# A change to a kernel

A Trainium2 kernel in raw Bass. Each change is traced through the code before it is run; then its result is given, and at the end why.

## The inputs

From the reference program:

~~~python
D_MODEL = 1024
BATCH = 1
SEQ = 256
DEPTH = 2
CHUNK = 64
HEAD_DIM = 64
D_POOL = D_MODEL // 4
POOL_WINDOWS = (2, 4, 8, 16)
N_POOL_GROUPS = len(POOL_WINDOWS)
POOL_GROUP = D_POOL // N_POOL_GROUPS
D_CHUNK = 3 * D_MODEL // 8
N_CHUNK_HEADS = D_CHUNK // HEAD_DIM
LEFT_CHUNKS = 8
BAND = (LEFT_CHUNKS + 1) * CHUNK
REL_CLIP = 128
D_SB = D_MODEL - D_POOL - D_CHUNK
N_SB_HEADS = D_SB // HEAD_DIM
SB_BLOCK = 128
D_IN = D_POOL + 3 * D_CHUNK + 3 * D_SB
D_FF = ((8 * D_MODEL // 3 + 127) // 128) * 128
N_EXPERTS = 8
TOP_K = 2
D_FF_EXPERT = D_FF
N_DENSE = (DEPTH + 1) // 2
N_MOE = DEPTH // 2
ALPHA = (2.0 * DEPTH) ** 0.25
BETA = (8.0 * DEPTH) ** -0.25
LN_EPS = 1e-5
RMS_EPS = 1e-6
NEG_INF = -1e30
DEPTH_2 = 4
N_MIXERS = 3
ROT_DIM = HEAD_DIM // 4
ROPE_THETA = 500000.0
NORM_EPS = 1e-6
D_FF_2 = 4 * D_MODEL
DIFF_HEADS = D_MODEL // (2 * HEAD_DIM)
DIFF_QK_WIDTH = DIFF_HEADS * 2 * HEAD_DIM
DIFF_V_DIM = 2 * HEAD_DIM
DENSE_Q_BLOCK = 128
MOBA_BLOCK = 256
def setup_inputs(seed=0):
    out = dict(first_inputs(seed))
    for name, value in second_inputs(seed + 1).items():
        if name != "x":
            out[name + "_2"] = value
    return out
def setup_inputs(seed=0):
    import zlib
    import numpy as np
    out = dict(_drawn_inputs(seed))
    spreads = {}
    factors = {'pool_scale': 3.129,
     'mlp_norm_g_2': 3.296,
     'diff_lam_q2_2': 4.708,
     'diff_subln_g_2': 3.842,
     'swa_b_in_2': 26.092,
     'swa_sinks_2': 18.114,
     'final_norm_g_2': 7.827}
    for name, (base, spread) in spreads.items():
        noise = np.random.default_rng([zlib.crc32(name.encode()), seed]).standard_normal(out[name].shape)
        drawn = base * np.exp(spread * noise) if base else spread * noise
        out[name] = __import__('jax').numpy.asarray(drawn.astype(out[name].dtype))
    for name, factor in factors.items():
        out[name] = (out[name] * factor).astype(out[name].dtype)
    return out
~~~

## The kernel

This version passes the check below. Parts that the changes do not touch are left out, as marked.

~~~python
import math
from contextlib import ExitStack
import concourse.bass as bass
from concourse import mybir
F32 = mybir.dt.float32
F32R = mybir.dt.float32r
I32 = mybir.dt.int32
U32 = mybir.dt.uint32
ALU = mybir.AluOpType
ACT = mybir.ActivationFunctionType
AX = mybir.AxisListType
P = 128
S, D = 256, 1024
# ... lines 14 to 23 left out
REL = 257
REVW = 384
HYB, DIFF, MOBA, SWA = range(4)
KIND = [HYB, HYB, DIFF, MOBA, SWA, DIFF]
NL = len(KIND)
NSOFT = {HYB: 6, DIFF: 16, MOBA: 16, SWA: 16}
NSTICK = {HYB: 6, DIFF: 0, MOBA: 0, SWA: 0}
VW = {HYB: 64, DIFF: 128, MOBA: 64, SWA: 64}
OGRP = {HYB: 3, DIFF: 2, MOBA: 4, SWA: 4}
# ... lines 33 to 35 left out
CHUNKS = {HYB: [(c * 512, 512) for c in range(5)],
          DIFF: [(0, 512), (1024, 512), (512, 512), (1536, 512), (2048, 512), (2560, 512)],
          MOBA: [(0, 512), (1024, 512), (512, 512), (1536, 512), (2048, 512), (2560, 512)],
# ... lines 39 to 45 stand in the diff
def before(per_layer):
    return [sum(per_layer[:l]) for l in range(len(per_layer) + 1)]
EV0 = before([2 * len(CHUNKS[k]) for k in KIND])
# ... lines 49 to 52 left out
ROPE0 = before([len(ROPES[k]) for k in KIND])
NAT = {HYB: 1, DIFF: 2, MOBA: 2, SWA: 2}
GRP0 = before([0 if l == 1 else len(WIDTHS[KIND[l]]) - NAT[KIND[l]] for l in range(NL)])
STEP0 = before([0 if l == 1 else 4 for l in range(NL)])
NORMED0 = before([{HYB: 6, DIFF: 8}.get(k, 0) for k in KIND])
NAT0 = before([0 if l == 1 else 2 * NAT[KIND[l]] for l in range(NL)])
ROOTS = [w for l in range(NL) for w in (
    [4, 2, 1, 1, 1, 1] if KIND[l] == HYB else [1, 1] + [2] * (8 * (KIND[l] == DIFF)) + [1, 1])] + [1, 1]
def proj_at(l, c, t):
    return EV0[l] + (2 * t + c if c < 2 else 2 * c + t) + 1
class Plan:
    def __init__(self):
# ... lines 65 to 67 left out
        self.proj, self.out, self.gate, self.up, self.down = [], [], [], [], []
        for l in range(NL):
# ... lines 70 to 73 left out
            gate, up, down = {}, {}, {}
            g0 = GRP0[l]
            if l == 1:
                n = N_EXP * NG
                def rise(kind, at, g):
                    at[g] = self.take(WIDTHS[HYB][g % NG] // 256, (kind, g + 1))
                for g in range(n + 2):
                    if g < n:
                        rise("gate_a", gate, g)
                        rise("up_a", up, g)
# ... lines 84 to 101 left out
    def take(self, n, last=None):
# ... lines 103 to 113 left out
PLAN = Plan()
# ... lines 115 to 128 left out
def build(nc, A, out, bias_scratch):
    with ExitStack() as ctx:
        def sb(name, shape, dt=F32, scope=ctx):
            return scope.enter_context(nc.sbuf_tensor(name, shape, dt))
        def sem(name):
            return ctx.enter_context(nc.semaphore(name))
# ... lines 135 to 137 left out
        whi = [sb(f"whi{s}", [P, 2048], F32R) for s in range(NH)]
# ... lines 139 to 173 left out
        minus = sb("minus", [P, P], F32R)
        with ExitStack() as mix:
# ... lines 176 to 200 stand in the diff
        with ExitStack() as ffn:
            sg = sb("sg", [P, 1024], scope=ffn)
            h_f = sb("h_f", [P, 1024], scope=ffn)
            h_hi = sb("h_hi", [P, 2, 1024], F32R, scope=ffn)
            h_lo = sb("h_lo", [P, 2, 1024], F32R, scope=ffn)
        with ExitStack() as moe_scope:
            e_sg = sb("e_sg", [P, 2, 512], scope=moe_scope)
            e_hf = sb("e_hf", [P, 2, 512], scope=moe_scope)
            e_hi = sb("e_hi", [P, 2, 2, 512], F32R, scope=moe_scope)
            e_lo = sb("e_lo", [P, 2, 2, 512], F32R, scope=moe_scope)
            xn_hi = sb("xn_hi", [P, NT, D], F32R, scope=moe_scope)
            xn_lo = sb("xn_lo", [P, NT, D], F32R, scope=moe_scope)
            iota = sb("iota", [P, S], scope=moe_scope)
            perm = sb("perm", [P, 2, NT, S], F32R, scope=moe_scope)
            perm_t = sb("perm_t", [P, 2, NT, S], F32R, scope=moe_scope)
            odd_hi = sb("odd_hi", [P, KT, S], F32R, scope=moe_scope)
            odd_lo = sb("odd_lo", [P, KT, S], F32R, scope=moe_scope)
        bank = [ctx.enter_context(nc.psum_tensor(f"bank{i}", [P, 512], F32)) for i in range(8)]
# ... lines 219 to 242 left out
        got = {n: sem(f"{n}_loaded") for n in names}
        rel_done, rel_stored = sem("rel_reversed"), sem("rel_stored")
# ... lines 245 to 248 left out
        proj_done, proj_ev = sem("proj_done"), sem("proj_evacuated")
# ... lines 250 to 252 left out
        rope_done, late_rope_done = sem("rope_done"), sem("late_rope_done")
# ... lines 254 to 304 left out
        def step_units(l, s):
            return PLAN.gate[l][0] if KIND[l] == HYB and s % 2 == 0 else PLAN.up[l][0 if KIND[l] == HYB else s % 2]
# ... lines 307 to 322 left out
        def last_units(l):
            n = len(WIDTHS[KIND[l]])
            return PLAN.down[l][n - 2] + PLAN.down[l][n - 1]
        def late_parts(l):
            return 4 * LATE[KIND[l]]
# ... lines 328 to 335 stand in the diff
            g = (HEAD0[l] + j) // 2
            return g, g if turn_bank(l, j) is turn_bank(l, j - 2) else g - 1
        def head_qk(l, j):
            return qk[j % 2 * HD:(j % 2 + 1) * HD, (HEAD0[l] + j) // 2 % 4]
        def pt_bank(l, j):
            return bank[4 if j + 3 <= late_parts(l) else 4 + j % 2]
        def head_cols(l, j):
# ... lines 343 to 345 left out
            if k == DIFF:
                return j * HD, D + j * HD, 2 * D + (j // 2) * 2 * HD
            if k == MOBA:
                return j * HD, D + j * HD, 2 * D + j * HD
            return j * HD, D + (j // 8) * HD, D + 2 * HD + (j // 8) * HD
        def pair_cols(l, j):
# ... lines 352 to 354 left out
            return q, TWICE + j // 8 * P if KIND[l] == SWA else k
# ... lines 356 to 358 left out
        def rotate(engine, link, parts, tmp_at):
            at, todo = 0, []
            for h0, n in parts:
# ... lines 362 to 378 left out
        def _(sp):
# ... lines 380 to 410 left out
            def small():
                sp.dma_start(rel_in[:], A["rel_bias"].rearrange("l h n -> (l h) n")).then_inc(got["rel"], 16)
                sp.dma_start(pool_scale[:], A["pool_scale"].partition_broadcast(P)).then_inc(got["pool_scale"], 16)
                sp.dma_start(pos_i[:], A["positions_2"][0].rearrange("(t p) -> p t", p=P),
                             allow_slow_non_contiguous=True).then_inc(got["pos"], 16)
                for i, n in enumerate(("diff_lam_q1_2", "diff_lam_k1_2", "diff_lam_q2_2", "diff_lam_k2_2")):
                    sp.dma_start(lam_in[:, i], A[n].partition_broadcast(P)).then_inc(got["lam"], 16)
                sp.dma_start(subg[:], A["diff_subln_g_2"].partition_broadcast(P)).then_inc(got["subg"], 16)
                sp.dma_start(router_w[:], A["moe_router"][0].rearrange("(k p) e -> p k e", p=P)).then_inc(
                    got["router"], 16)
                sp.dma_start(sinks[:], A["swa_sinks_2"][0].partition_broadcast(P)).then_inc(got["sinks"], 16)
            def load_toeplitz(l):
                sp.dma_start(toep[:], bass.AP(bias_scratch.tensor, l * 6 * REVW,
                                              [[1, P], [REVW, 6], [1, S]])).then_inc(got["toep"], 16)
            def load_pool_m():
                sp.dma_start(pool_m[:], A["pool_m"]).then_inc(got["pool_m"], 16)
            def load_dense(l):
# ... lines 428 to 433 left out
                for g in range(len(ws) + 1):
                    if g < len(ws):
                        if k == HYB:
                            load_cols(PLAN.gate[l][g], A["ffn_wg"][0], g * 512, ws[g])
                        load_cols(PLAN.up[l][g], wu, g * 512, ws[g])
                    if g:
                        load_rows(PLAN.down[l][g - 1], wd, (g - 1) * 512)
                    if g == 2:
                        load_gains(2 if k == HYB else 1)
            def load_experts():
                def gate(g):
                    load_cols(PLAN.gate[1][g], A["moe_wg"][0][g // NG], g % NG * 512, WIDTHS[HYB][g % NG])
                def up(g):
                    load_cols(PLAN.up[1][g], A["moe_wu"][0][g // NG], g % NG * 512, WIDTHS[HYB][g % NG])
                n = N_EXP * NG
                for g in range(n + 2):
                    if g < n:
                        gate(g)
                        if g == 0:
                            sp.wait_ge(normed, NORMED0[2])
                            sp.dma_start(iota[:], A["iota"]).then_inc(got["iota"], 16)
                        up(g)
                    if g == 1:
                        load_gains(3)
                    if g >= 2:
                        load_rows(PLAN.down[1][g - 2], A["moe_wd"][0][(g - 2) // NG], (g - 2) % NG * 512)
            load_x(0)
            for l in range(NL):
                for c, (col, width) in enumerate(CHUNKS[KIND[l]]):
# ... lines 463 to 465 left out
                    if l == 0 and c == 1:
                        load_pool_m()
                        sp.dma_start(pool_w[:], A["pool_w"].rearrange("l g c d -> c l g d")).then_inc(
                            got["pool_w"], 16)
                    if l == 0 and c == 2:
                        sp.dma_start(cst[:, P:], A["cst"][:, P:]).then_inc(cst_loaded, 16)
# ... lines 472 to 478 stand in the diff
                            sp.wait_ge(normed, NORMED0[2])
                            sp.dma_start(swa_bias, A["swa_b_in_2"][0].partition_broadcast(P)).then_inc(
                                got["swa_bias"], 16)
                if l == 0:
                    sp.wait_ge(rel_done, 2)
                    sp.dma_start(bias_scratch, rel_rev[:]).then_inc(rel_stored, 16)
# ... lines 485 to 496 left out
        def _(pool):
# ... lines 498 to 507 left out
            def stick_masks(l):
                for h in range(NSTICK[KIND[l]]):
# ... lines 510 to 515 left out
                    pool.tensor_tensor(zm[:, b % 2], zs[:, b % 2], cst[:, C_STRICTNEG:C_STRICTNEG + 384],
# ... lines 517 to 522 left out
            for l in range(NL):
                if KIND[l] != HYB:
                    roots(2)
                if KIND[l] == SWA:
                    pool.wait_ge(rope_sin, 1)
                    pool.wait_ge(proj_ev, EV0[l + 1])
                    rotate(pool, link, [(8, 8)], late_tmp).then_inc(late_rope_done, 1)
                stick_masks(l)
                roots({HYB: 5, DIFF: 10}.get(KIND[l], 2))
            roots(2)
        @block.tensor
        def _(pe):
            pe.wait_ge(ident_loaded, 16)
            def turn(q, t):
                if q == 0:
                    pe.wait_ge(x_loaded[t], 16)
                else:
                    pe.wait_ge(nat_ready, 2 * (2 * (q // 3) - (q % 3 == 0)) + t + 1)
                for kq in range(2):
                    for k in range(4):
                        mm = pe.transpose(bank[2 * t + kq][:, k * P:(k + 1) * P],
                                          source(q)[:, t, (4 * kq + k) * P:(4 * kq + k + 1) * P], ident)
                    mm.then_inc(turned, 1)
            def turn_mixed(l, s):
                if KIND[l] in (MOBA, SWA):
# ... lines 548 to 551 left out
                    t, k = (s, i) if s < 2 else (i // 2, 2 * s + i % 2)
                    mm = pe.transpose(bank[(2, 3, 0, 1)[s]][:, i * P:(i + 1) * P], y[:, t, k * P:(k + 1) * P], ident)
                mm.then_inc(turned, 1)
# ... lines 555 to 561 stand in the diff
                        c = (2 * gp + g) * HD
                        for t in range(NT):
                            mm = pe.matmul(bank[gp][0:HD, g * S:(g + 1) * S], h_mix[:, t, c:c + HD],
                                           pool_m[:, t, 2 * gp + g, :], start=(t == 0), stop=(t == NT - 1))
                    mm.then_inc(pool_done, 1)
            def pool_map(l):
                pe.wait_ge(got["pool_w"], 16)
# ... lines 569 to 574 left out
            def project_part(l, c, j, t):
                units, width = PLAN.proj[l][c], CHUNKS[KIND[l]][c][1]
                u, k1 = units[j], 2048 // width
                hi, lo = as_k(whi[u % NH], k1), as_k(wlo[u % NR], k1)
                for k in range(k1):
# ... lines 580 to 582 left out
                    for i, (a, b) in enumerate(((xt_hi, hi), (xt_lo, hi), (xt_hi, lo))):
# ... lines 584 to 587 left out
                elif t == NT - 1:
                    mm.then_inc(used[u % NR], 1)
            def project(l):
                def tile(c, t, j):
                    if c == 0 and j == 0:
                        pe.wait_ge(t_lo, 12 * l + 2 * t + 2)
                    if c >= 2 and j == 0:
                        old = {(0, 0): (0, 0), (0, 1): (1, 0), (1, 0): (0, 1), (1, 1): (1, 1)}[c % 2, t]
                        pe.wait_ge(proj_ev, proj_at(l, *old) if c < 4 else proj_at(l, c - 2, t))
                    project_part(l, c, j, t)
                n = [len(PLAN.proj[l][c]) for c in range(2)]
                for t in range(NT):
                    for j in range(n[0]):
                        tile(0, t, j)
                    for j in range(n[1]):
                        if t == 0 and j == n[1] - 1:
                            turn(3 * l, 1)
# ... lines 605 to 613 left out
            def project_late(l, p):
                c, j, t = late_part(l, p)
                if p >= 4 and j == 0:
                    pe.wait_ge(proj_ev, proj_at(l, c - 1, t))
                project_part(l, c, j, t)
            def fold_rows(u, a_hi, a_lo, k, kk, t, begin, end):
                hi, lo = as_rows(whi[u % NH]), as_rows(wlo[u % NR])
                if t == 0:
                    split_ready(u, kk)
                for i, (a, b) in enumerate(((a_hi, hi), (a_lo, hi), (a_hi, lo))):
                    for half in range(2):
                        mm = pe.matmul(bank[4 + 2 * t + half][:, :], a[:, k, t * P:(t + 1) * P],
                                       b[:, kk, half * 512:(half + 1) * 512],
                                       start=begin and i == 0, stop=end and i == 2)
# ... lines 628 to 630 left out
            def fold(units, g, first, between=None):
                a_hi, a_lo = hidden(g)
                for j, u in enumerate(units):
                    if j and between is not None:
                        between()
                    for t in range(NT):
                        for kk in range(2):
                            mm = fold_rows(u, a_hi, a_lo, 2 * j + kk, kk, t, first and j == 0 and kk == 0, False)
                    mm.then_inc(used[u % NR], 1)
            def turn_in_last(q, t, n, units, kk, turn_at):
                if t == 1 and n == units - 1 and kk == turn_at and q < 3 * NL:
# ... lines 642 to 656 stand in the diff
                if KIND[l] == HYB:
                    rows(1, 0)
                    turn_mixed(l, 2)
                    turn_mixed(l, 3)
                    rows(0, 1)
                else:
# ... lines 663 to 672 stand in the diff
                units = last_units(l)
                for t in range(NT):
                    for n, u in enumerate(units):
# ... lines 676 to 678 left out
                        for kk in range(2):
                            turn_in_last(3 * l + 3, t, n, len(units), kk, int(KIND[l] == HYB))
                            end = n == len(units) - 1 and kk == 1
                            mm = fold_rows(u, *hidden(g), 2 * (n % 2) + kk, kk, t, False, end)
                        if t == 1:
                            mm.then_inc(used[u % NR], 1)
                        elif end:
                            mm.then_inc(acc_done, 1)
            def rise(units, b, done):
                n = len(units)
                k1 = KT // n
                for j, u in enumerate(units):
                    split_ready(u, 1)
                    hi, lo = as_k(whi[u % NH], k1), as_k(wlo[u % NR], k1)
                    for f in range(2 * n):
                        for k in range(k1):
                            kx = j * k1 + k
                            for i, (a, w) in enumerate(((xt_hi, hi), (xt_lo, hi), (xt_hi, lo))):
# ... lines 697 to 701 left out
            def step(l, s, units):
                t, all_units = s // 2, step_units(l, s)
                for j in units:
                    u = all_units[j]
                    hi, lo = as_k(whi[u % NH], 4), as_k(wlo[u % NR], 4)
                    for k in range(4):
# ... lines 708 to 710 left out
                        for i, (a, b) in enumerate(((xt_hi, hi), (xt_lo, hi), (xt_hi, lo))):
# ... lines 712 to 815 left out
            def matmuls(e, t, u, j, n, b, ahead=()):
                x_hi, x_lo = tokens(e)
                k1, width = KT // n, 256 * n
                hi, lo = as_k(whi[u % NH], k1), as_k(wlo[u % NR], k1)
# ... lines 820 to 829 left out
            def gate_of(e, wide, i):
# ... lines 831 to 836 left out
                for j, u in enumerate(units):
                    last = j == len(units) - 1
# ... lines 839 to 845 left out
                    mm.then_inc(gate_a if last else used[u % NR], 1)
            def up_of(e, wide, i):
# ... lines 848 to 852 left out
                for j, u in enumerate(units):
                    last = j == len(units) - 1
# ... lines 855 to 861 left out
                    mm.then_inc(up_a if last else used[u % NR], 1)
# ... lines 863 to 881 left out
            def fold_hidden(e, wide, i):
# ... lines 883 to 887 left out
                for j, u in enumerate(units):
                    hi, lo = as_rows(whi[u % NH]), as_rows(wlo[u % NR])
# ... lines 890 to 967 left out
            def moe():
                router(0)
                turn(5, 1)
# ... lines 971 to 999 left out
            def soft_heads(l):
                kind = KIND[l]
                n, dv, og, late = NSOFT[kind], VW[kind], OGRP[kind], late_parts(l)
                for i in range(n + 4):
                    if i == 0:
                        if kind == HYB:
# ... lines 1006 to 1019 stand in the diff
                    elif i == 8 and kind != HYB:
# ... lines 1021 to 1026 stand in the diff
                        pe.wait_ge(qk_ready, g // 2 + 1)
                        if g >= 2:
                            pe.wait_ge(z_read, g - 1)
                        b = bank[g % 2]
                        q = head_qk(l, j)
                        plain = kind != HYB
                        pe.matmul(b[:, 0:P], q[:, 0:P], q[:, 2 * P:3 * P], start=True, stop=plain)
                        if not plain:
                            pe.wait_ge(got["toep"], 16 * (l + 1))
                            pe.matmul(b[:, 0:P], flip8, toep[:, j, P:2 * P], start=False, stop=True)
                        mm = pe.matmul(b[:, P:3 * P], q[:, P:2 * P], q[:, 2 * P:4 * P], start=True, stop=plain)
# ... lines 1038 to 1044 stand in the diff
                        s = SOFT0[l] + j
                        pe.wait_ge(p_ready, s + 1)
                        if s:
                            pe.wait_ge(pt_ready, s if i <= late + 2 else s - 1)
                        for m in range(3):
                            mm = pe.transpose(pt_bank(l, j)[:, m * P:(m + 1) * P],
                                              z[:, s % 4, m * P:(m + 1) * P], ident)
                        mm.then_inc(pt_done, 1)
# ... lines 1053 to 1058 stand in the diff
                        for s in range(2):
                            turn_mixed(l, s)
            def values(l, j, w, dv, og, order, vcol):
# ... lines 1062 to 1125 left out
        def _(act):
# ... lines 1127 to 1131 left out
            def hi(u, halves=None):
                if u >= NU:
                    return
                if u >= NH:
                    wait_used(act, u - NH)
# ... lines 1137 to 1140 left out
                if halves is None:
                    act.activation(whi[u % NH][:, :], raw[u % NR][:, :], ACT.Copy).then_inc(hi_ready[u % NR], 2)
                else:
                    for half in halves:
                        h = slice(half * 1024, (half + 1) * 1024)
                        act.activation(whi[u % NH][:, h], raw[u % NR][:, h], ACT.Copy).then_inc(hi_ready[u % NR], 1)
            def after(units):
                for u in units:
                    hi(u + NH)
            def turn(q, t):
                for kq in range(2):
                    n = 2 * t + kq
                    act.wait_ge(turned, 4 * q + n + 1)
                    act.activation(xt_hi[:, 4 * kq:4 * kq + 4, t * P:(t + 1) * P],
                                   bank[n][:, :].rearrange("p (k s) -> p k s", k=4), ACT.Copy).then_inc(t_hi, 1)
# ... lines 1156 to 1167 left out
            def evacuate(l, c, t):
                if KIND[l] != SWA:
                    col, width = CHUNKS[KIND[l]][c]
                    act.wait_ge(proj_done, proj_at(l, c, t))
                    act.activation(h_of(l)[:, t, col:col + width], proj_bank(l, c, t)[:, 0:width],
                                   ACT.Copy).then_inc(proj_ev, 1)
# ... lines 1174 to 1194 left out
            def soft_heads(l):
                kind = KIND[l]
# ... lines 1197 to 1225 left out
            def stick_heads(l):
# ... lines 1227 to 1232 left out
                for p in range(0, n, 2):
# ... lines 1234 to 1241 left out
                    act.activation(es[:], es[:], ACT.Exp, scale=-1.0).then_inc(achain, 1)
# ... lines 1243 to 1247 left out
                    for h in (p, p + 1):
# ... lines 1249 to 1251 left out
                        act.activation(es[:, b % 2], es[:, b % 2], ACT.Ln, bias=cst[:, C_ONECOL:C_ONECOL + 1]).then_inc(
# ... lines 1253 to 1261 left out
            def step(l, s):
                act.wait_ge(step_done, STEP0[l] + s + 1)
                hyb = KIND[l] == HYB
                place = sg[:, s // 2 * 512:(s // 2 + 1) * 512] if hyb else nat_place(l, s % 2, s // 2)
                act.activation(place, step_bank(l, s)[:, :], ACT.Silu if hyb else ACT.Relu).then_inc(step_act, 1)
            def dense(l):
# ... lines 1268 to 1280 left out
                else:
# ... lines 1282 to 1287 left out
                    after(PLAN.down[l][0])
                for g in range(NAT[k], n):
                    gate, up = PLAN.gate[l].get(g, []), PLAN.up[l][g]
                    fn, done, b = (ACT.Silu, gate_done, 0) if k == HYB else (ACT.Relu, up_done, 2 * (g % 2))
                    after(gate if k == HYB else up[:-1])
# ... lines 1293 to 1295 left out
                    elif k == HYB:
                        act.wait_ge(step_mid, NAT0[l] + 2)
                    for i in range(len(up)):
                        ins = act.activation(sg[:, i * 512:(i + 1) * 512], bank[b + i][:, :], fn)
# ... lines 1300 to 1313 stand in the diff
                def take_tokens(e, g):
                    act.wait_ge(gathered, e * 8 + (g + 1))
# ... lines 1316 to 1336 left out
                def split_b(g):
# ... lines 1338 to 1340 left out
                    if g >= 2:
                        wait_used(act, PLAN.down[1][g - 2][-1])
# ... lines 1343 to 1348 left out
                def give_result(e):
                    wait_used(act, PLAN.down[1][e * NG + NG - 1][-1])
# ... lines 1351 to 1358 left out
                gate, up, down = PLAN.gate[1], PLAN.up[1], PLAN.down[1]
# ... lines 1360 to 1374 left out
                for g in range(N_EXP * NG):
# ... lines 1376 to 1380 left out
                    if i == 1 and e:
                        after(down[g - 2])
# ... lines 1383 to 1389 left out
                    if more:
                        after(up[g + 1])
# ... lines 1392 to 1394 left out
                    if g and (i or not e):
                        after(down[g - 1])
                    between(e, i, 2)
                give_result(N_EXP - 1)
            def setup():
                act.wait_ge(got["router"], 16)
# ... lines 1401 to 1410 left out
            for l in range(NL):
                if l == 0:
                    turn(0, 0)
                    for half in range(2):
# ... lines 1415 to 1422 stand in the diff
                    stick_heads(l)
                for s in (2, 3):
                    turn_mixed(l, s)
                norms(PLAN.out[l], 3 * l + 2, KIND[l] != HYB)
                if l == 1:
# ... lines 1428 to 1433 left out
                    turn(6, 0)
                    hi(PLAN.proj[2][0][0] - 1 + NH)
                    square()
                    turn(6, 1)
# ... lines 1438 to 1441 left out
        def _(dve):
# ... lines 1443 to 1449 left out
            def lo(u, halves=None):
                if u >= NU:
                    return
                if halves is None:
                    dve.wait_ge(hi_ready[u % NR], u // NR * 2 + 2)
                    dve.tensor_tensor(wlo[u % NR][:, :], raw[u % NR][:, :], whi[u % NH][:, :].bitcast(F32),
                                      ALU.subtract).then_inc(lo_ready[u % NR], 2)
                else:
                    for half in halves:
                        h = slice(half * 1024, (half + 1) * 1024)
                        dve.wait_ge(hi_ready[u % NR], u // NR * 2 + half + 1)
                        dve.tensor_tensor(wlo[u % NR][:, h], raw[u % NR][:, h], whi[u % NH][:, h].bitcast(F32),
                                          ALU.subtract).then_inc(lo_ready[u % NR], 1)
            def after(units):
                for u in units:
                    lo(u + NH)
            def turn(q, t):
                for kq in range(2):
                    n = 2 * t + kq
                    dve.wait_ge(t_hi, 4 * q + n + 1)
                    dve.tensor_tensor(xt_lo[:, 4 * kq:4 * kq + 4, t * P:(t + 1) * P],
                                      bank[n][:, :].rearrange("p (k s) -> p k s", k=4),
                                      xt_hi[:, 4 * kq:4 * kq + 4, t * P:(t + 1) * P].bitcast(F32),
                                      ALU.subtract).then_inc(t_lo, 1)
# ... lines 1474 to 1594 left out
            def reverse_rel():
                dve.wait_ge(got["rel"], 16)
                dve.tensor_copy(rel_rev[:, 127:REVW], rel_in[:, REL - 1::-1]).then_inc(rel_done, 1)
                dve.tensor_copy(rel_rev[:, 0:127], rel_in[:, REL - 1:REL].broadcast_to([12, 127])).then_inc(rel_done, 1)
            def setup():
# ... lines 1600 to 1603 left out
                dve.wait_ge(got["lam"], 64)
# ... lines 1605 to 1609 left out
                dve.wait_ge(got["pos"], 16)
# ... lines 1611 to 1629 left out
                dve.wait_ge(got["subg"], 16)
                for l, d in DIFF_SLOT.items():
                    link(dve.tensor_scalar(subg[:, d], subg[:, d], 1.0 - LAMBDA_INIT[l], None, ALU.mult))
            def add_bias(l, c, t):
                if KIND[l] == SWA:
                    col, width = CHUNKS[SWA][c]
                    dve.wait_ge(proj_done, proj_at(l, c, t))
                    dve.tensor_tensor(h_qkv[:, t, col:col + width], proj_bank(l, c, t)[:, 0:width],
                                      swa_bias[:, col:col + width], ALU.add).then_inc(proj_ev, 1)
            def project(l):
                for c in range(2):
                    add_bias(l, c, 0)
                for c in range(first_late(l)):
                    units = PLAN.proj[l][c]
# ... lines 1644 to 1654 stand in the diff
                if l == 2 and part == 0:
# ... lines 1656 to 1662 stand in the diff
                    for i in range(2):
                        ins = dve.tensor_copy(twice[:, :, :, i], keys)
                ins.then_inc(rope_done, 1)
            def finish_group(l, order, soft):
                kind = KIND[l]
                og, dv = OGRP[kind], VW[kind]
# ... lines 1669 to 1679 left out
                else:
                    j = slice(j0, j0 + og)
                    if kind == SWA:
                        link(dve.tensor_tensor(sums[:, :, j], sums[:, :, j], esink[:, :, j], ALU.add))
                    link(dve.reciprocal(rinv[:, :, j], sums[:, :, j]))
                    if kind == DIFF:
# ... lines 1686 to 1689 left out
                    if kind == DIFF:
# ... lines 1691 to 1701 left out
                    else:
                        at = (D_POOL if kind == HYB else 0) + j0 * HD
# ... lines 1704 to 1706 left out
            def soft_heads(l):
                kind = KIND[l]
                n = NSOFT[kind]
                mask = cst[:, {HYB: C_CHUNK, SWA: C_WINDOW}.get(kind, C_CAUSAL):][:, 0:384]
                if kind == SWA:
                    dve.wait_ge(got["sinks"], 16)
                for i in range(n + 4):
                    j = i - 1
                    if 0 <= j < n:
# ... lines 1716 to 1724 left out
                        if kind == SWA:
                            dve.tensor_scalar(nmx[:, :, j], mx[:, :, j], sinks[:, j:j + 1], -1.0, ALU.max,
# ... lines 1727 to 1739 stand in the diff
                    j = i - 4
                    if 0 <= j < n:
                        finish_group(l, j, True)
                    if i < late_parts(l):
# ... lines 1744 to 1746 left out
            def stick_heads(l):
                n = NSTICK[HYB]
                def take_scores(h):
# ... lines 1750 to 1755 left out
                    dve.tensor_scalar(zs[:, b % 2], bank[g % 2][:, 0:384], SCALE, None, ALU.mult).then_inc(z_read, 1)
                def softplus(p):
                    for h in (p, p + 1):
# ... lines 1759 to 1762 left out
                        ins = dve.scalar_tensor_tensor(out=sps[:, b % 2], in0=zs[:, b % 2], scalar=0.0,
                                                       in1=es[:, b % 2], op0=ALU.max, op1=ALU.add)
# ... lines 1765 to 1828 left out
            def gates_of(l):
                after(PLAN.out[1][-2:-1])
                dve.wait_ge(logits, 1)
                parts = bank[4][:, 0:32].rearrange("p (t h e) -> p t h e", t=NT, h=2)
# ... lines 1833 to 1862 left out
            def moe():
                gate, up, down = PLAN.gate[1], PLAN.up[1], PLAN.down[1]
# ... lines 1865 to 1906 left out
                dve.wait_ge(got["iota"], 16)
# ... lines 1908 to 1966 left out
            def dense(l):
# ... lines 1968 to 1979 left out
                else:
# ... lines 1981 to 1992 left out
                    after(PLAN.down[l][0])
                for g in range(NAT[k], n):
                    up, w = PLAN.up[l][g], 2 * ws[g]
# ... lines 1996 to 1998 left out
                    after(up[:-1])
# ... lines 2000 to 2002 left out
                    if k == HYB:
                        dve.wait_ge(up_done, hb + g + 1)
                        for i in range(len(up)):
                            c = slice(i * 512, (i + 1) * 512)
                            ins = dve.tensor_tensor(h_f[:, c], sg[:, c], bank[2 + i][:, :], ALU.mult)
# ... lines 2008 to 2019 stand in the diff
                if l == 0:
# ... lines 2021 to 2028 stand in the diff
                if KIND[l] == HYB:
                    dve.wait_ge(got["pool_scale"], 16)
# ... lines 2031 to 2041 left out
                if KIND[l] == DIFF:
# ... lines 2043 to 2104 left out
~~~

## The check

Each version is built for the chip and then run in the instruction-level simulator with its race detector on. The run must end, and the outputs must be finite and agree with the reference within bounds. A version can fail by a data race, a semaphore race, a deadlock, NaN or inf, wrong values, a read of memory that it has not written, or a refusal by the build. The simulator fills memory that was never written with NaN and refuses most reads of bytes that still belong to an earlier tile.

## Change 1, to the kernel above

~~~diff
--- before.py
+++ after.py
@@ -39,7 +39,7 @@
           SWA: [(1024, 256), (0, 512), (512, 512)]}
 LATE = {HYB: 2, DIFF: 2, MOBA: 2, SWA: 1}
 ROPES = {DIFF: [[(0, 8), (16, 8)], [(8, 8), (24, 8)]], MOBA: [[(0, 8), (16, 8)], [(8, 8), (24, 8)]],
-         SWA: [[(0, 8), (16, 2)]], HYB: []}
+         SWA: [[(16, 2)], [(0, 8)]], HYB: []}
 WIDTHS = {HYB: [512] * 5 + [256], DIFF: [512] * 8, MOBA: [512] * 8, SWA: [512] * 8}
 NG = len(WIDTHS[HYB])
 NR, NH = 6, 4
@@ -176,25 +176,24 @@
             qk = sb("qk", [P, 4, 512], scope=mix)
             z = sb("z", [P, 4, 384], scope=mix)
             pt = sb("pt", [P, 4, 384], scope=mix)
+            zs = sb("zs", [P, 2, 384], scope=mix)
+            es = sb("es", [P, 2, 384], scope=mix)
             with ExitStack() as early:
                 pool_m = sb("pool_m", [P, NT, 4, S], scope=early)
                 pool_t = sb("pool_t", [HD, 4, S], scope=early)
             with ExitStack() as rope:
                 rope_tmp = sb("rope_tmp", [P, 2, 1024], scope=rope)
                 late_tmp = sb("late_tmp", [P, 512], scope=rope)
-            zs = sb("zs", [P, 2, 384], scope=mix)
-            es = sb("es", [P, 2, 384], scope=mix)
             sps = sb("sps", [P, 2, 384], scope=mix)
             zm = sb("zm", [P, 2, 384], scope=mix)
-            with ExitStack() as rel:
-                rel_in = sb("rel_in", [12, REL], scope=rel)
-                rel_rev = sb("rel_rev", [12, REVW], scope=rel)
             with ExitStack() as hyb:
                 toep = sb("toep", [P, 6, S], scope=hyb)
                 h_mix = sb("h_mix", [P, NT, 2560], scope=hyb)
                 pool_w = sb("pool_w", [HD, 2, 4, HD], scope=hyb)
                 lam_in = sb("lam_in", [P, 4, 2, HD], scope=hyb)
                 pool_scale = sb("pool_scale", [P, 2, D_POOL], scope=hyb)
+                rel_in = sb("rel_in", [12, REL], scope=hyb)
+                rel_rev = sb("rel_rev", [12, REVW], scope=hyb)
             swa_bias = sb("swa_bias", [P, 6 * S], scope=mix)[:, 0:1280]
             h_qkv = sb("h_qkv", [P, NT, 3072], scope=mix)
             o_tmp = sb("o_tmp", [P, NT, 2, P], scope=mix)
@@ -328,8 +327,11 @@
         def late_part(l, p):
             return first_late(l) + p // 4, p % 4 // 2, p % 2
         def late_used(l, i):
+            n = late_parts(l)
+            last = n - 1 if KIND[l] != HYB else n
             return [(PLAN.proj[l][late_part(l, p)[0]][late_part(l, p)[1]], half)
-                    for p, half in ((i - 1, 0), (i - 2, 1)) if 0 <= p < late_parts(l) and p % 2 == 1]
+                    for p, half in ((i - 1, 0), (i - 2, 1), (i - 5, 1))
+                    if 0 <= p < n and p % 2 == 1 and (half == 0 or (p == last) == (p == i - 5))]
         def turn_bank(l, j):
             return bank[2 if j < NSOFT[KIND[l]] and j <= late_parts(l) else 2 + j // 2 % 2]
         def pairs_before(l, j):
@@ -472,7 +474,6 @@
                         small()
                     if c == (2 if KIND[l] == SWA else 3):
                         if l == 1:
-                            load_pool_m()
                             load_toeplitz(1)
                         load_gains(3 if KIND[l] == HYB else 1)
                         if l == 2:
@@ -555,7 +556,7 @@
             def split_ready(u, half):
                 pe.wait_ge(lo_ready[u % NR], u // NR * 2 + half + 1)
             def pool_means(l):
-                pe.wait_ge(got["pool_m"], 16 * (l + 1))
+                pe.wait_ge(got["pool_m"], 16)
                 pe.wait_ge(proj_ev, proj_at(l, 0, 1))
                 for gp in range(2):
                     for g in range(2):
@@ -642,15 +643,15 @@
                     turn(q, 0)
             def out_project(l):
                 units, q = PLAN.out[l], 3 * l + 1
-                def rows(n, t):
+                def rows(n, t, parts=(0, 1)):
                     u, end = units[n], n == len(units) - 1
                     if end and t == 1:
                         turn(3 * l + 2, 0)
-                    for kk in range(2):
+                    for kk in parts:
                         mm = fold_rows(u, xt_hi, xt_lo, 2 * n + kk, kk, t, n == 0 and kk == 0, end and kk == 1)
-                    if t == 1:
+                    if t == 1 and 1 in parts:
                         mm.then_inc(used[u % NR], 1)
-                    elif end:
+                    elif t == 0 and end:
                         mm.then_inc(acc_done, 1)
                 pe.wait_ge(t_lo, 4 * q + 2)
                 rows(0, 0)
@@ -663,10 +664,13 @@
                     turn_mixed(l, 2)
                     rows(1, 0)
                     turn_mixed(l, 3)
+                    rows(0, 1, (0,))
                 pe.wait_ge(t_lo, 4 * q + 4)
                 rows(2, 0)
                 rows(3, 0)
-                for n in range(int(KIND[l] == HYB), 4):
+                if KIND[l] != HYB:
+                    rows(0, 1, (1,))
+                for n in range(1, 4):
                     rows(n, 1)
             def fold_last(l):
                 hb, ng = GRP0[l] - NAT[KIND[l]], len(WIDTHS[KIND[l]])
@@ -1006,14 +1010,12 @@
                             pe.wait_ge(proj_ev, EV0[l] + 4)
                         project_late(l, 0)
                         if kind != HYB:
-                            pe.wait_ge(rope_done, ROPE0[l] + 1)
+                            pe.wait_ge(rope_done, ROPE0[l] + (2 if kind == SWA else 1))
                     if i == 1:
                         pe.wait_ge(proj_ev, EV0[l] + 2 * first_late(l))
                     if i == 2 and kind == HYB:
                         pe.wait_ge(pool_read, l + 1)
-                    if i == 4:
-                        pe.wait_ge(proj_ev, EV0[l] + (10 if kind in (DIFF, MOBA) else 2))
-                    if i == late + 1:
+                    if i == late + 2:
                         pe.wait_ge(proj_ev, EV0[l + 1])
                     if i == 8 and kind == SWA:
                         pe.wait_ge(late_rope_done, 1)
@@ -1021,6 +1023,8 @@
                         pe.wait_ge(rope_done, ROPE0[l] + 2)
                     if i < n and i % 2 == 0:
                         turn_heads(l, i)
+                    if i == 1:
+                        project_late(l, 1)
                     j = i - 1
                     if 0 <= j < n:
                         g = HEAD0[l] + j
@@ -1038,7 +1042,7 @@
                         if not plain:
                             mm = pe.matmul(b[:, P:3 * P], flip8, toep[:, j, :], start=False, stop=True)
                         mm.then_inc(scored, 1)
-                    if 0 < i < late:
+                    if 1 < i < late:
                         project_late(l, i)
                     j = i - 3
                     if 0 <= j < n:
@@ -1053,6 +1057,8 @@
                     j = i - 4
                     if 0 <= j < n:
                         s = SOFT0[l] + j
+                        if j == 0:
+                            pe.wait_ge(proj_ev, EV0[l] + (10 if kind in (DIFF, MOBA) else 2))
                         pe.wait_ge(pt_ready, s + 1)
                         values(l, j, pt[:, s % 4], dv, og, j, head_cols(l, j)[2])
                     if i == n and kind != HYB:
@@ -1300,14 +1306,14 @@
                     ins.then_inc(act_done, 1)
                     if k == HYB and g == 1:
                         take_nat(l, 0, 1)
-                    after(up if k == HYB else up[-1:])
+                    if g < n - 1:
+                        after(up if k == HYB else up[-1:])
                     w = 2 * ws[g]
                     act.wait_ge(h_mid, hb + g + 1)
                     if g >= 2:
                         wait_used(act, PLAN.down[l][g - 2][-1])
                     act.activation(h_hi[:, g % 2, 0:w], h_f[:, 0:w], ACT.Copy).then_inc(hh_ready, 1)
-                    if g < n - 1:
-                        after(PLAN.down[l][g - 1])
+                    after(PLAN.down[l][g - 1] if g < n - 1 else up if k == HYB else up[-1:])
                     if l == 0 and g == 1:
                         setup()
             def moe():
@@ -1415,8 +1421,7 @@
                         hi(0, (half,))
                     for u in range(1, NH):
                         hi(u, (0, 1))
-                        if u == 2:
-                            turn(0, 1)
+                    turn(0, 1)
                 project(l)
                 soft_heads(l)
                 if KIND[l] == HYB:
@@ -1644,11 +1649,11 @@
                     after(units[:-1])
                     for t in range(int(c < 2), NT):
                         add_bias(l, c, t)
+                    if KIND[l] == SWA:
+                        turn_pairs(l, c, EV0[l] + 3 + c)
                     after(units[-1:])
                     if l == 0 and c == 1:
                         reverse_rel()
-                    if KIND[l] == SWA and c == 1:
-                        turn_pairs(l, 0, EV0[l] + 4)
                     if KIND[l] in (DIFF, MOBA) and c % 2 == 1:
                         turn_pairs(l, c // 2, EV0[l] + 2 * c + 2)
             def turn_pairs(l, part, evacuated):
@@ -1656,7 +1661,7 @@
                     dve.wait_ge(rope_sin, 1)
                 dve.wait_ge(proj_ev, evacuated)
                 ins = rotate(dve, link, ROPES[KIND[l]][part], rope_tmp[:, part])
-                if KIND[l] == SWA:
+                if KIND[l] == SWA and part == 0:
                     link(ins)
                     keys = h_qkv[:, :, D:D + 2 * HD].rearrange("p t (g c) -> p t g c", c=HD)
                     twice = h_qkv[:, :, TWICE:TWICE + 4 * HD].rearrange("p t (g i c) -> p t g i c", g=2, i=2)
@@ -1727,13 +1732,13 @@
                                               ALU.mult).then_inc(nmx_ready, 1)
                         else:
                             dve.tensor_scalar(nmx[:, :, j], mx[:, :, j], -1.0, None, ALU.mult).then_inc(nmx_ready, 1)
-                    for u, half in late_used(l, i):
-                        lo(u + NH, (half,))
                     j = i - 3
                     if 0 <= j < n and kind != DIFF:
                         s = SOFT0[l] + j
                         dve.wait_ge(pt_done, s + 1)
                         dve.tensor_copy(pt[:, s % 4], pt_bank(l, j)[:, 0:384]).then_inc(pt_ready, 1)
+                    for u, half in late_used(l, i):
+                        lo(u + NH, (half,))
                     if i == n + 1 and kind != HYB:
                         for s in range(2):
                             turn_mixed(l, s)
@@ -2008,12 +2013,12 @@
                     else:
                         ins = dve.tensor_tensor(h_f[:, 0:w], sg[:, 0:w], sg[:, 0:w], ALU.mult)
                     ins.then_inc(h_mid, 1)
-                    after(up[-1:])
+                    if g < n - 1:
+                        after(up[-1:])
                     dve.wait_ge(hh_ready, hb + g + 1)
                     dve.tensor_tensor(h_lo[:, g % 2, 0:w], h_f[:, 0:w], h_hi[:, g % 2, 0:w].bitcast(F32),
                                       ALU.subtract).then_inc(hl_ready, 1)
-                    if g < n - 1:
-                        after(PLAN.down[l][g - 1])
+                    after(PLAN.down[l][g - 1] if g < n - 1 else up[-1:])
                     if l == 0 and g == 1:
                         setup()
             for l in range(NL):
@@ -2021,8 +2026,7 @@
                     turn(0, 0)
                     for u in range(NH):
                         lo(u, (0, 1))
-                        if u == 2:
-                            turn(0, 1)
+                    turn(0, 1)
                 if KIND[l] == SWA:
                     dve.wait_ge(got["swa_bias"], 16)
                 project(l)
~~~

### Trace

**Step 1. The hunks.**
- `ROPES[SWA]`: one rope part becomes two, key columns first. `ROPE0` grows through `len`.
- SBUF: `zs`, `es` move in front of the `early` scope. `rel_in`, `rel_rev` move to the end of `hyb`.
- `late_used`: a third candidate `(i - 5, 1)`.
- SP: `load_pool_m()` at layer 1 is removed. `pool_means` waits for 16 on `got["pool_m"]`.
- `out_project`: `rows` takes `parts`, and the order changes for non-HYB layers.
- PE `soft_heads`: the waits on `proj_ev` move, and `project_late(l, 1)` precedes the scores.
- ACT and DVE `dense`: the last group's `after` moves. `turn(0, 1)` moves behind the loop.
- DVE: `turn_pairs` of SWA runs per chunk, and `lo` moves behind the `pt` copy.

**Step 2. How overlapping scopes place buffers.** The `early`, `rope`, `rel` and `hyb` blocks close at once, so their names alias what is allocated next. Is that reuse real? `swa_bias` waits for `normed` before its load, and its odd size `6 * S` equals `toep`, so `h_qkv` would start where `h_mix` does. The layout relies on release and reuse. Offsets below count bytes per partition after `pt`.

Before:
- `pool_m` 2*4*256*4 = 8192: [0, 8192). `pool_t` 4096: [8192, 12288).
- `rope_tmp` [0, 8192), `late_tmp` [8192, 10240).
- `zs`, `es`, `sps`, `zm`, 3072 each: [0, 12288).
- `toep` 6144: [12288, 18432). `swa_bias` starts at 12288 too.

The four score buffers fill exactly the `early` span, so `toep` and `swa_bias` lay clear of the pool and rope buffers.

After:
- `zs`, `es`: [0, 6144).
- `pool_m` [6144, 14336), `pool_t` [14336, 18432).
- `rope_tmp` [6144, 14336), `late_tmp` [14336, 16384).
- `sps` [6144, 9216), `zm` [9216, 12288).
- `toep` [12288, 18432). `h_mix` from 18432.
- `swa_bias` [12288, 17408) of its 6144.

The new layout puts `toep` over the last 2048 bytes of `pool_m` and over all of `pool_t`.

**Step 3. Was the move for the FFN?** `ffn` starts at the base of `mix`: 4096 + 4096 + 8192 + 8192 = 24576. Formerly `pool_m` began at 8192 + 6144 + 6144 = 20480, under `h_lo`. It now begins at 26624, beyond the `ffn` span. So the layer-0 FFN no longer harms it, which explains the dropped reload. The other aliases remain to be tested.

**Step 4. `toep` against the pool buffers in layer 0.** SP loads `pool_m` at `l == 0 and c == 1`. Later it runs `sp.wait_ge(rel_done, 2)` and stores `rel_rev`. The layer-0 Toeplitz load stands in omitted lines, but PE demands it: `pe.wait_ge(got["toep"], 16 * (l + 1))` before the scores. Does anything order it after the pool work? `rel_done` comes from DVE after chunk 1's `add_bias` and `after`, and says nothing of `pool_done`. PE reads `pool_m` in `pool_means`, and `pool_t` carries its result to `pool_map`. No printed line has SP wait on `pool_done` or `pool_read`. The old layout needed no such wait, as the old `toep` shared bytes only with `rel_in`/`rel_rev`. The exact hidden waits cannot be read, so layer 1 is run next, where the lines are printed.

**Step 5. `toep` in layer 1.** At `c == 3` SP runs `load_toeplitz(1)` straight after the chunk's weight loads. Those are paced by the ring of weight slots. PE's `pool_means(1)` reads `pool_m[:, t, 2 * gp + g, :]`, whose t = 1 blocks 2 and 3 are bytes [12288, 14336), behind only `got["pool_m"] >= 16` and `proj_ev`. The DMA writes those bytes. The printed block has no wait tying it to that read or to the `pool_t` traffic. The Trainium skill's DMA page says the ordering available is the completion semaphore, and that the same queue does not order two DMAs; so even `pool_m`'s first load and the first `toep` load are unordered writes to common bytes unless a hidden line intervenes.

**Step 6. The dropped reload.** Could `pool_m` survive layer 0 at all? `softplus` on DVE writes `out=sps[:, b % 2]`, bytes [6144, 9216), and Pool writes `zm[:, b % 2]`, bytes [9216, 12288), for six stick heads (`NSTICK[HYB]` = 6). These cover three quarters of `pool_m`, and `toep` covers the rest. Layer 1 then multiplies by scores, masks and Toeplitz rows in place of the pooling matrix: `pe.wait_ge(got["pool_m"], 16)` is already met from layer 0. The values are wrong even on a schedule without a race.

**Step 7. `swa_bias` against rope.** It is loaded at l = 2 and read in layer 4. `rope_tmp[:, 1]` is [10240, 14336), written by DVE in layers 2 and 3 (`ROPES` has two parts). It shares [12288, 14336) with `swa_bias`. The load waits only for `NORMED0[2]`.

**Step 8. `rel_in`, `rel_rev`.** They are now after `pool_scale`, inside `hyb`, and overlap no other `hyb` name. They are written once and read in layer 0 only. Clean.

**Step 9. SWA rope.** `first_late` is 3 - 1 = 2. For c = 0 the target `EV0 + 3` is `proj_at(l, 0, 1)` = 2 + 0 + 1. For c = 1 it is `EV0 + 4`. DVE makes those increments itself in `add_bias` just before. `rope_done` rises twice, and PE waits `ROPE0 + 2`. This closes.

**Step 10. `late_used`.** For DIFF n = 8, last = 7. At p = 3: i = 4 gives half 0, i = 5 half 1 (`p == last` false, `p == i - 5` false). At p = 7: i = 8 half 0, i = 9 no, i = 12 half 1. For HYB last = 8, never an odd p < 8, so the old pattern holds. Each half appears once.

**Step 11. `out_project`.** Row unit 0, t = 1, kk = 0 runs early and kk = 1 later; the `used` increment follows `1 in parts`, so it fires once. HYB calls `rows(0, 1)` whole. Balanced.

**Step 12. Weighing.** The semaphore counts look consistent. The layout move is the fault: `toep` lies over live pool buffers, and pool DMA, PE reads and the Toeplitz DMA have no printed ordering. The clobbered `pool_m` would also give wrong values in layer 1, but an unordered overlap with `toep` can already arise in layer 0. The forecast is a data race, with wrong values or a stale-tile read as the alternatives.

Verdict before the run: it fails with a data race (chance of passing: 5 in 100).

### Result

The version failed with a data race.

~~~text
RaceCondition: Single-core race (core 0)
WRITE(toep) without proper synchronization with prior op READ(pool_m) which is PE instruction #118, but this WRITE is only synchronized with PE instructions through #112. The current op is SDMA packets on HWDGE queue of SP (qSPDynamicHW) engines 0,1,2,3,4,5,6,7,8,9,10,11,12,13,14,15 (#31 on engine 0).
Prior Instruction I-1404 :  PE Matmult out=[dt.float32@bank1_set:[[512, 64], [1, 256]]] in=[dt.float32@pool_m_set+1536:[[2048, 128], [1, 256]], dt.float32@h_mix_set+2688:[[5120, 128], [1, 64]]] start_tensor_calc=False stop_tensor_calc=True tile_size=(128, 64) tile_position=(0, 0) 
Current Instruction I-89 :  SP DMACopy wait:S[rel_stored]>=16 out=[dt.float32@toep_set:[[1536, 128], [256, 6], [1, 256]]] in=[dt.float32@bias_scratch_set:[[1, 128], [384, 6], [1, 256]]] queue=qSPDynamicHW mode=Copy oob_is_err=True cce_op=AluOpType.bypass single_packet=False ant_dge_precooked=True  update:S[toep_loaded]+=16
~~~

## Trying a fix

Step 4 found this, with step 2's layout. I-89, waiting on `rel_stored`, is the layer-0 `toep` load; I-1404 reads `pool_m` at 1536 = 1024 + 512: t = 1, block 2. PE #118 exceeds #112. Steps 6 and 7 need the old order and reload too; HYB's `late + 2` is never reached.

~~~diff
--- before.py
+++ after.py
@@ -177,6 +177,4 @@
             z = sb("z", [P, 4, 384], scope=mix)
             pt = sb("pt", [P, 4, 384], scope=mix)
-            zs = sb("zs", [P, 2, 384], scope=mix)
-            es = sb("es", [P, 2, 384], scope=mix)
             with ExitStack() as early:
                 pool_m = sb("pool_m", [P, NT, 4, S], scope=early)
@@ -185,4 +183,6 @@
                 rope_tmp = sb("rope_tmp", [P, 2, 1024], scope=rope)
                 late_tmp = sb("late_tmp", [P, 512], scope=rope)
+            zs = sb("zs", [P, 2, 384], scope=mix)
+            es = sb("es", [P, 2, 384], scope=mix)
             sps = sb("sps", [P, 2, 384], scope=mix)
             zm = sb("zm", [P, 2, 384], scope=mix)
@@ -475,4 +475,5 @@
                     if c == (2 if KIND[l] == SWA else 3):
                         if l == 1:
+                            load_pool_m()
                             load_toeplitz(1)
                         load_gains(3 if KIND[l] == HYB else 1)
@@ -557,5 +558,5 @@
                 pe.wait_ge(lo_ready[u % NR], u // NR * 2 + half + 1)
             def pool_means(l):
-                pe.wait_ge(got["pool_m"], 16)
+                pe.wait_ge(got["pool_m"], 16 * (l + 1))
                 pe.wait_ge(proj_ev, proj_at(l, 0, 1))
                 for gp in range(2):
@@ -1016,5 +1017,5 @@
                     if i == 2 and kind == HYB:
                         pe.wait_ge(pool_read, l + 1)
-                    if i == late + 2:
+                    if i == min(late + 2, n + 3):
                         pe.wait_ge(proj_ev, EV0[l + 1])
                     if i == 8 and kind == SWA:
~~~

The pool and rope buffers again end by byte 12288, where `toep` and `swa_bias` start, and the second load brings `got["pool_m"]` to 32 for layer 1. The total space does not grow. HYB waits for its late chunks at i = 9, as before; other kinds keep i = `late + 2`. The remaining risk is a second fault behind the first, in the moved late projections, the split rows or the delayed `after` calls, whose left-out partners cannot be checked. Chance of passing: 77 in 100.

The patched version passed the check.

The run confirms the patch only as a whole: old order of `zs` and `es`, reload, count per layer, and the `min` wait. With `toep` clear of `pool_m` this cures the race, though the patched version was not run on a chip. It gives up the single load of `pool_m` for both layers. The `min(late + 2, n + 3)` hunk was not tested alone; whether HYB needs that wait rests on left-out lines, so it may add order only.

## Why change 1 failed

The deciding rule comes from the message and the code: a DMA's overwrite must be ordered behind the last engine read of the same bytes. The chain that the Toeplitz load waits on begins with `reverse_rel` on DVE and says nothing of `pool_means`. Before the change no wait was needed, since `toep` began where the `early` bytes ended. On a chip the engines and DMA synchronise only through semaphores, by the skill pages, so the Toeplitz data could land under the matmul; not run.

The trace in hindsight. Steps 2 and 4 decided it: the byte layout, and a `toep` load with no wait on the pool matmuls. Step 5 named the very block, but in layer 1; the message settles that the pair is in layer 0, which steps 4 and 12 left possible because the load stands in left-out lines.

Step 4 is false in "shared bytes only with `rel_in`/`rel_rev`": `swa_bias` also began at 12288 then, as step 2 itself says.

Step 6's second fault, `pool_m` clobbered before layer 1, is not in the patched version, which reloads it and waits for `16 * (l + 1)`. Step 7's overlap of `swa_bias` with `rope_tmp` is gone too, since `rope_tmp` is back at [0, 8192). How much of it `rotate` uses is left out, and no run reported either fault.

Step 12's "no printed ordering" is too wide: `pool_means` waits for `got["pool_m"]`, which orders the first pool load before the PE reads. It holds for the Toeplitz load against those reads.

No step noticed that the moved wait at `late + 2` = 10 falls outside HYB's loop, which ends at i = 9.

To carry over. When buffers in closed, reused scopes are reordered, add up old and new byte ranges and, for each newly overlapping pair, find what orders the later write behind the last access to the earlier contents, and check that no contents still needed are overwritten.
